# A change to a kernel

A Trainium2 kernel in raw Bass. Each change is traced through the code before it is run; then its result is given, and at the end why.

## The inputs

From the reference program:

~~~python
D_MODEL = 1024
BATCH = 1
SEQ = 1024
DEPTH = 2
RET_HEADS = 4
RET_DK = 128
RET_DV = 256
RET_CHUNK = 128
RET_THETA = 10000.0
DIL_HEADS = 8
DIL_HD = 64
DIL_PAIRS = ((128, 1), (512, 4), (2048, 16))
DIL_BLOCK = 128
ROPE_THETA = 500000.0
ROPE_DIMS = DIL_HD // 4
GDN_HEADS = 8
GDN_DK = 128
GDN_DV = 128
GDN_CHUNK = 64
GDN_CONV = 4
D_FF = 2816
FFN_CONV = 3
DN_ALPHA = (2.0 * DEPTH) ** 0.25
DN_BETA = (8.0 * DEPTH) ** -0.25
EPS = 1e-5
N_EVEN = (DEPTH + 1) // 2
N_ODD = DEPTH // 2
RET_QK_W = RET_HEADS * RET_DK
RET_V_W = RET_HEADS * RET_DV
DIL_W = DIL_HEADS * DIL_HD
EV_IN = 2 * RET_QK_W + 2 * RET_V_W + 3 * DIL_W
EV_MIX = RET_V_W + DIL_W
GDN_W = GDN_HEADS * GDN_DK
OD_IN = 4 * GDN_W + 2 * GDN_HEADS
kernel_name = "hybrid_retention_dilated_gdn_deepnorm"
F32 = jnp.float32
_drawn_inputs = setup_inputs
def setup_inputs(seed: int = 0) -> dict:
    key = jax.random.key(seed)
    ks = jax.random.split(key, 20)
    nrm = lambda kk, shape, scale: jax.random.normal(kk, shape, F32) * scale
    x = nrm(ks[0], (BATCH, SEQ, D_MODEL), 1.0)
    start = jax.random.randint(ks[1], (BATCH, 1), 0, 4096, dtype=jnp.int32)
    positions = start + jnp.arange(SEQ, dtype=jnp.int32)[None, :]
    ev_w_in = nrm(ks[2], (N_EVEN, D_MODEL, EV_IN), D_MODEL ** -0.5)
    ev_w_out = nrm(ks[3], (N_EVEN, EV_MIX, D_MODEL), EV_MIX ** -0.5 * DN_BETA)
    od_w_in = nrm(ks[4], (N_ODD, D_MODEL, OD_IN), D_MODEL ** -0.5)
    od_conv_w = nrm(ks[5], (N_ODD, GDN_CONV, 3 * GDN_W), GDN_CONV ** -0.5)
    od_a_log = jnp.log(jax.random.uniform(ks[6], (N_ODD, GDN_HEADS), F32, 1.0, 16.0))
    dt = jnp.exp(jax.random.uniform(ks[7], (N_ODD, GDN_HEADS), F32, math.log(1e-3), math.log(1e-1)))
    od_dt_bias = dt + jnp.log(-jnp.expm1(-dt))
    od_norm_w = 1.0 + nrm(ks[8], (N_ODD, GDN_DV), 0.02)
    od_w_out = nrm(ks[9], (N_ODD, GDN_W, D_MODEL), GDN_W ** -0.5 * DN_BETA)
    ffn_w_up = nrm(ks[10], (DEPTH, D_MODEL, 2 * D_FF), D_MODEL ** -0.5)
    ffn_conv_w = nrm(ks[11], (DEPTH, FFN_CONV, 2 * D_FF), FFN_CONV ** -0.5)
    ffn_conv_b = nrm(ks[12], (DEPTH, 2 * D_FF), 0.01)
    ffn_w_down = nrm(ks[13], (DEPTH, D_FF, D_MODEL), D_FF ** -0.5 * DN_BETA)
    ln1_g = 1.0 + nrm(ks[14], (DEPTH, D_MODEL), 0.02)
    ln1_b = nrm(ks[15], (DEPTH, D_MODEL), 0.01)
    ln2_g = 1.0 + nrm(ks[16], (DEPTH, D_MODEL), 0.02)
    ln2_b = nrm(ks[17], (DEPTH, D_MODEL), 0.01)
    return {"x": x, "positions": positions, "ev_w_in": ev_w_in, "ev_w_out": ev_w_out,
            "od_w_in": od_w_in, "od_conv_w": od_conv_w, "od_a_log": od_a_log,
            "od_dt_bias": od_dt_bias, "od_norm_w": od_norm_w, "od_w_out": od_w_out,
            "ffn_w_up": ffn_w_up, "ffn_conv_w": ffn_conv_w, "ffn_conv_b": ffn_conv_b,
            "ffn_w_down": ffn_w_down, "ln1_g": ln1_g, "ln1_b": ln1_b,
            "ln2_g": ln2_g, "ln2_b": ln2_b}
def setup_inputs(seed=0):
    import zlib
    import numpy as np
    out = dict(_drawn_inputs(seed))
    spreads = {}
    factors = {'od_norm_w': 24.525, 'ffn_conv_b': 8.0, 'ln1_b': 3.571, 'ln2_b': 3.768}
    for name, (base, spread) in spreads.items():
        noise = np.random.default_rng([zlib.crc32(name.encode()), seed]).standard_normal(out[name].shape)
        drawn = base * np.exp(spread * noise) if base else spread * noise
        out[name] = __import__('jax').numpy.asarray(drawn.astype(out[name].dtype))
    for name, factor in factors.items():
        out[name] = (out[name] * factor).astype(out[name].dtype)
    return out
~~~

## The kernel

This version passes the check below. Parts that the changes do not touch are left out, as marked.

~~~python
from contextlib import ExitStack
import numpy as np
import concourse.bass as bass
import concourse.mybir as mybir
from concourse.alu_op_type import AluOpType as ALU
P = 128
SEQ = 1024
D = 1024
TT = SEQ // P
KD = D // P
NB = 512
HALF_T = TT // 2
# ... lines 13 to 38 left out
    def sbuf(self, name, shape, dt=F32, side=None):
        return self.ctx.enter_context(self.nc.sbuf_tensor(f"{self.prefix}_{name}", shape, dt, side=side))
    def psum(self, name, shape, dt=F32):
        return self.ctx.enter_context(self.nc.psum_tensor(f"{self.prefix}_{name}", shape, dt))
    def sem(self, name):
        self.sems.append(self.nc.alloc_semaphore(name=f"{self.prefix}_{name}"))
        return self.sems[-1]
# ... lines 46 to 74 left out
        for sem in self.w_in[:len(self.sources)]:
# ... lines 76 to 131 left out
class Late:
    FIRST = 6
    def __init__(self, y, gain_b, bias_b, stats, mean_var, rstd, power, ident, out, hi, raw, total, half=False):
        self.total, self.blocks = total, (1,) if half else (0, 1)
        self.y, self.gain_b, self.bias_b, self.stats, self.mean_var = y, gain_b, bias_b, stats, mean_var
        self.rstd, self.power, self.ident, self.out, self.hi, self.raw = rstd, power, ident, out, hi, raw
# ... lines 138 to 176 left out
    def copy(self, act):
        for t in range(self.FIRST, TT):
            tok = slice(t * P, (t + 1) * P)
            turned = self.place(t).rearrange("p (k t) -> p k t", t=P)
            act.wait_ge(self.turned, t - self.FIRST + 1)
            act.copy(self.hi[:, :, tok], turned).then_inc(self.hi_copied, 1)
            act.copy(self.raw[:, :, tok], turned).then_inc(self.raw_copied, 1)
# ... lines 184 to 245 left out
        H = GDN_HEADS
# ... lines 247 to 257 left out
        H = GDN_HEADS
        sc.sbuf("first_chunk", [P, 10 * H * P + (LEVELS + 1) * BLK])
    def load_decay(self, sp, gc_rows):
        H = GDN_HEADS
# ... lines 262 to 270 left out
def project_tokens(nc, name, xhi, xlo, w, n_tiles, out, x_dram=None, beside=None, func=ACT.Copy,
                   stored=None, first=None, places=None):
    with ExitStack() as ctx:
        sc = Scope(nc, ctx, name)
# ... lines 275 to 298 left out
        def half(h):
# ... lines 300 to 304 left out
        def _(sp):
# ... lines 306 to 310 left out
            def load_x(h, k):
                sp.dma_start(x_raw[:, k, half(h)], x_dram[:, k, half(h)]).then_inc(x_in[h][k], 16)
# ... lines 313 to 327 left out
        def _(act):
# ... lines 329 to 331 left out
            def split_x(h, k):
                act.wait_ge(x_in[h][k], 16)
                act.copy(xhi[:, k, half(h)], x_raw[:, k, half(h)]).then_inc(x_hi_ready, 1)
# ... lines 335 to 370 left out
        def _(dve):
            def split_x(h, k):
                dve.wait_ge(x_hi_ready, h * KD + k + 1)
                dve.tensor_tensor(xlo[:, k, half(h)], x_raw[:, k, half(h)], f32(xhi[:, k, half(h)]),
# ... lines 375 to 432 left out
        sc = Scope(nc, ctx, name)
# ... lines 434 to 747 left out
def ffn_up(nc, kept, xhi, xlo, x_raw, w_raw, w, taps_dram, h_dram, h_stored, first, places, following, rows, ident, late=None):
# ... lines 749 to 753 left out
        sc = Scope(nc, ctx, kept.prefix + "_tiles")
# ... lines 755 to 762 left out
        bank = acc[:].rearrange("p s g (f t) -> p (s g f) t", f=2)
# ... lines 764 to 1167 left out
def project_out(nc, name, a, k_tiles, w, resid, gain, bias, ident, out, hi=None, place=None,
                first=None, following=None, rows=None, a_stored=None, lead=None, raw=None, spread=False, more=None):
    with ExitStack() as ctx:
        sc = Scope(nc, ctx, name)
# ... lines 1172 to 1540 left out
def project_blocks(nc, name, w, resid, gain, bias, out, one, first, rows, a_stored, lead, lent, space=None, turning=None):
# ... lines 1542 to 1548 left out
    with ExitStack() as ctx:
        sc = Scope(nc, ctx, name)
# ... lines 1551 to 1588 left out
        LEFT, RIGHT = slice(0, NB), slice(NB, 2 * NB)
# ... lines 1590 to 1624 left out
        def tile(n, t):
            half, cols = ((1, LEFT), (0, RIGHT), (0, LEFT), (0, LEFT), (0, RIGHT), (1, LEFT), (1, RIGHT))[n]
            return y[:, HALF_T * half + t, cols]
# ... lines 1628 to 1926 left out
        if turning:
            return Late(y, gain_b, bias_b, stats, mean_var, rstd, power, ident, out, hi, raw, bank(P3, HALF_T - 1), half=True)
def block_half(sc, name, part, side=None):
    held = sc.sbuf(name, [P, KF // 2, HALF], side=side)
    return held, [sc.sbuf(f"own_{part}_{half}", [P, 2, HALF], F32R, side=side) for half in ("hi", "lo")]
def project_heads(nc, name, a, w, resid, gain, bias, ident, out, hi, raw, place, first, following, held, a_held):
# ... lines 1933 to 1936 left out
    with ExitStack() as ctx:
        sc = Scope(nc, ctx, name)
# ... lines 1939 to 1973 left out
        def half(step):
# ... lines 1975 to 2005 left out
        def _(act):
            def split_a(step):
# ... lines 2008 to 2011 left out
                act.copy(a_hi[:, step % 2], a[:, step % KD, half(step)]).then_inc(a_hi_done, 1)
# ... lines 2013 to 2092 left out
        def _(dve):
            dve.memset(power[:], -0.5).then_inc(power_set, 1)
            def split_a(step):
                dve.wait_ge(a_hi_done, step + 1)
                dve.tensor_tensor(a_lo[:, step % 2], a[:, step % KD, half(step)], f32(a_hi[:, step % 2]), ALU.subtract
# ... lines 2098 to 2159 left out
def inverse_frequencies():
    def steps(theta, n_rot):
        half = np.arange(n_rot // 2, dtype=np.float32)
        return np.power(np.float32(theta), -half * np.float32(2) / np.float32(n_rot))
# ... lines 2164 to 2221 left out
    return mask.astype(np.float32), np.concatenate([xi, zeta], 1).astype(np.float32), [float(x) for x in np.exp(P * lg)]
# ... lines 2223 to 2236 left out
def retention(nc, hp, hp_stored, mask_dram, chunk_decay, ident, cos, sin, a, dil_q, dil_k, chunk):
    H, W = RET_HEADS, RET_HEADS * RET_DK
# ... lines 2239 to 2242 left out
    with ExitStack() as ctx:
        sc = Scope(nc, ctx, "ret")
# ... lines 2245 to 2260 left out
        bank = sc.psum("bank", [P, 8, NB])
        t_ps = bank[:, 0:3].rearrange("p b n -> p (b n)").rearrange("p (h t) -> p h t", t=P)
# ... lines 2263 to 2399 left out
        def _(pe):
# ... lines 2401 to 2404 left out
            def output(n):
                pe.wait_ge(y_done, 8 + 4 * n + 4)
                for c in range(2 * H):
                    mm = pe.transpose(t_ps[:, c], y[:, c // 2, (c % 2) * P:(c % 2 + 1) * P], ident[:])
                mm.then_inc(y_turned, 1)
            def body(n, s, prev, one, two):
                if not prev:
                    keep_busy(pe, t_ps[:, 0], ident, 4)
# ... lines 2413 to 2415 left out
                for h in range(2 * H):
                    pe.transpose(t_ps[:, h], rot[s][:, h], ident[:])
                pe.wait_ge(scaled_done, 2 + n + 1)
                for h in range(H):
                    mm = pe.transpose(t_ps[:, 2 * H + h], scaled[:, h], ident[:])
# ... lines 2421 to 2433 left out
                if not prev:
                    keep_busy(pe, t_ps[:, 2 * H], ident, 14)
                pe.wait_ge(qk_rot, 2 + 2 * n + 2)
                for c in range(NBH // 4):
                    mm = pe.transpose(t_ps[:, 2 * H + c], small[:, s, c * P:(c + 1) * P], ident[:])
# ... lines 2439 to 2453 left out
            keep_busy(pe, t_ps[:, 2 * H], ident, 38)
            output(TT - 1)
            keep_busy(pe, t_ps[:, 2 * H], ident, 8)
        @block.scalar
        def _(act):
# ... lines 2459 to 2463 left out
            def output(n):
                act.wait_ge(y_turned, 1 + n + 1)
                act.copy(a[:, 0:2 * H, ds(n * P, P)], t_ps[:, 0:2 * H]).then_inc(y_copied, 1)
            def body(n, s, prev, one, two):
# ... lines 2468 to 2472 left out
                act.copy(feat[:], t_ps).then_inc(feat_ready, 1)
                act.wait_ge(dq_turned, n + 1)
                act.mul(dil_q[:, :, ds(n * P, P)], t_ps[:, 2 * H:3 * H], DIL_HD ** -0.5).then_inc(dq_copied, 1)
# ... lines 2476 to 2515 left out
def dilated(nc, hp, masks, ident, parts, q_t, k_t, a):
    V0 = RET_IN + 2 * DIL_W
    H, K0 = DIL_HEADS, RET_HEADS * RET_DV // P
# ... lines 2519 to 2521 left out
    with ExitStack() as ctx:
        sc = Scope(nc, ctx, "dil")
# ... lines 2524 to 2538 left out
        bank = sc.psum("bank", [P, 8, NB])
# ... lines 2540 to 2628 left out
        def _(pe):
# ... lines 2630 to 2643 left out
            def turn_probs(u, high):
                for h in range(H // 2):
                    for b in range(0 if has_before(u) else 1, 2):
                        mm = pe.transpose(pt_ps[:, 2 * h + b], probs[:, u % 2, high * (H // 2) + h, b * P:(b + 1) * P],
                                          ident[:])
                mm.then_inc(pt_high if high else pt_low, 1)
# ... lines 2650 to 2687 left out
        def _(act):
            def exps(u, high):
                for h in range(H // 2 * high, H // 2 * (high + 1)):
# ... lines 2691 to 2694 left out
            def copy_probs(u, high):
                act.wait_ge(pt_high if high else pt_low, u + 1)
                half = slice(H, 2 * H) if high else slice(0, H)
                act.copy(own(probs_t[:, half], has_before(u)), own(pt_ps, has_before(u))
                         ).then_inc(high_copied if high else low_copied, 1)
# ... lines 2700 to 2705 left out
            for u in range(UNITS):
                for high in range(2):
                    copy_probs(u, high)
                    if u + 1 < UNITS:
                        exps(u + 1, high)
# ... lines 2711 to 2717 left out
        def _(dve):
            def maxima(u):
# ... lines 2720 to 2725 left out
                for h in range(H):
# ... lines 2727 to 2731 left out
                    if h % 4 == 3:
                        half = slice(h - 3, h + 1)
                        dve.wait_ge(maxed, 8 * u + h + 1)
                        dve.tensor_scalar(neg_peak[:, u % 2, half], peak[:, u % 2, half], -1.0, None, ALU.mult
# ... lines 2736 to 2804 left out
def conv_tokens(nc, name, xhi, xlo, x_raw, w_raw, w, taps_dram, ident, n_tiles, feat, out, sumsq, first, places, following, stored, late):
# ... lines 2806 to 2814 left out
    with ExitStack() as ctx:
        sc = Scope(nc, ctx, name)
# ... lines 2817 to 2824 left out
        bank = sc.psum("acc", [P, BANKS, HALF])
# ... lines 2826 to 2904 left out
        def _(pe):
# ... lines 2906 to 2953 left out
            low, high = range(KH), range(KH, KD)
# ... lines 2955 to 2974 left out
            whole_part(1, 0, 1, low, True, False)
            whole_part(1, 0, 0, range(KD), True, True)
            mm = whole_part(1, 0, 1, high, False, True)
            mm.then_inc(whole_done, 1)
            pe.wait_ge(evicted, 1)
            mm = whole_part(1, 1, 1, low, True, False)
            mm.then_inc(early_done, 1)
            whole_part(1, 1, 0, range(KD), True, True)
            mm = whole_part(1, 1, 1, high, False, True)
# ... lines 2984 to 3265 left out
        sc = Scope(nc, ctx, name)
# ... lines 3267 to 3441 left out
def project_decay(sc, lent, xhi, xlo, w_dram, a_log, dt_bias, upper, ident, gates, sumsq, gc_rows):
    H = GDN_HEADS
# ... lines 3444 to 3455 left out
    half = sc.sbuf("half", [P, TT, H])
    both = lent[0][:, 0:TT * 4 * H].rearrange("p (t h) -> p t h", t=TT)
# ... lines 3458 to 3522 left out
    def lengths(pool):
        pool.memset(half[:], 0.5).then_inc(len_step, 1)
        pool.tensor_scalar(k_len[:], k_sumsq, 1e-6, None, ALU.add).then_inc(len_step, 1)
        pool.wait_ge(len_step, 2)
        pool.tensor_tensor(k_len[:], k_len[:], half[:], ALU.pow).then_inc(len_step, 1)
# ... lines 3528 to 3540 left out
        step(dve.memset(c_next[:], 0.0))
        dve.wait_ge(shared_done, 1)
        dve.tensor_copy(shared, lent[0][0:4 * H]).then_inc(shared_copied, 1)
        dve.wait_ge(shared_copied, 1)
        dve.wait_ge(rows_done, 1)
        dve.tensor_tensor(rows[:, HALF:SEQ], lent[1][0:4 * H], shared, ALU.add).then_inc(rows_copied, 1)
        dve.wait_ge(rows_done, 2)
        dve.tensor_copy(rows[:, 0:HALF], lent[0][0:4 * H]).then_inc(rows_copied, 1)
        dve.wait_ge(projected, 1)
        dve.tensor_copy(acc[:], both[:, :, 0:2 * H]).then_inc(joined, 1)
        dve.wait_ge(joined, 1)
        dve.tensor_tensor(acc[:], acc[:], both[:, :, 2 * H:4 * H], ALU.add).then_inc(joined, 1)
        dve.wait_ge(joined, 2)
        step(dve.tensor_tensor(t[4][:], acc[:, :, H:2 * H], dt[:].unsqueeze(1).broadcast_to([P, TT, H]), ALU.add))
        step(dve.tensor_scalar(t[1][:], t[4][:], -1.0, None, ALU.mult))
        step(dve.tensor_tensor(t[1][:], t[1][:], t[4][:], ALU.min))
        step(dve.tensor_copy(t[0][:], acc[:, :, 0:H]))
        dve.wait_ge(a_step, 2)
        step(dve.tensor_scalar(t[2][:], t[1][:], 1.0, None, ALU.add))
        step(dve.tensor_scalar(t[5][:], t[2][:], -1.0, None, ALU.add))
        step(dve.tensor_scalar(t[6][:], t[5][:], 0.0, None, ALU.is_equal))
        step(dve.tensor_tensor(t[5][:], t[5][:], t[6][:], ALU.add))
        step(dve.reciprocal(t[5][:], t[5][:]))
        dve.wait_ge(a_step, 4)
        step(dve.tensor_tensor(t[3][:], t[3][:], t[5][:], ALU.mult))
        step(dve.tensor_tensor(t[3][:], t[3][:], t[6][:], ALU.add))
        step(dve.tensor_tensor(t[3][:], t[3][:], t[1][:], ALU.mult))
        step(dve.tensor_scalar(t[4][:], t[4][:], 0.0, None, ALU.max))
        step(dve.tensor_tensor(t[4][:], t[4][:], t[3][:], ALU.add))
        step(dve.tensor_tensor(t[4][:], t[4][:], rate[:].unsqueeze(1).broadcast_to([P, TT, H]), ALU.mult))
        step(dve.tensor_scalar(g[:], t[4][:], -1.0, None, ALU.mult))
        step(dve.tensor_scalar(t[7][:], t[0][:], 1.0, None, ALU.add))
        dve.reciprocal(beta[:], t[7][:]).then_inc(split, 1)
    def chunk_sums(dve):
        def step(op):
            count[0] += 1
            op.then_inc(d_step, 1)
            dve.wait_ge(d_step, count[0])
        dve.wait_ge(summed, 1)
        step(dve.tensor_copy(gc[:].rearrange("p t h -> p (t h)"), sums))
        dve.tensor_copy(exp_all[:].rearrange("p t h -> p (t h)"), whole).then_inc(split, 1)
        step(dve.tensor_tensor(exp_rest[:].rearrange("p t h -> p (t h)"), whole,
                               gc[:].rearrange("p t h -> p (t h)"), ALU.subtract))
        step(dve.tensor_copy(turned_gc[:], turned_sums))
        step(dve.tensor_scalar(c[:], k_sumsq, 1e-6, None, ALU.add))
        step(dve.reciprocal(c[:], c[:]))
        dve.wait_ge(split, 4)
        step(dve.tensor_tensor(c[:], c[:], beta[:], ALU.mult))
    return Beside(loads=loads, act_early=split_hi, dve_early=split_lo, pe_early=project, pe_between=turn,
                  dve_mid=gate_steps, dve_late=chunk_sums, act_mid=exponentials, act_late=chunk_exponentials, pe_halfway=sum_chunks, pool=lengths)
LEVELS = 6
BLK = P // 2
def delta_constants():
    i = np.arange(P)
    upper = (i[None, :] >= i[:, None]).astype(np.float32)
    r, j = i[:, None] % BLK, np.arange(BLK)[None, :]
    first = -((r // 2 == j // 2) & (r < j)).astype(np.float32)
    unit = (r == j).astype(np.float32)
    joins = []
    for level in range(1, LEVELS):
        b = 2 ** level
        joins.append((r // (2 * b) == j // (2 * b)) & (r % (2 * b) >= b) & (j % (2 * b) < b))
    return upper, np.stack([first, unit]), np.stack(joins).astype(np.float32)
def delta_rule(nc, feat, kv, gc_rows, gate_dram, norm_w, upper, ident, gates, gate_stored, kv_stored, a, following, chunk):
    H = GDN_HEADS
    HG = H // 2
    LV = 2 * LEVELS
    JV = 2 * (LEVELS - 1)
    beta, g, gc, exp_rest, exp_all, c, cc, k_len, q_eps = gates
    gate_stores = 16 * (GDN_W // NB) + 16
    with ExitStack() as ctx:
        sc = Scope(nc, ctx, "gdn")
        chunk.place(sc)
        x, x_t, gc_row, first, joins = chunk.x, chunk.x_t, chunk.gc_row, chunk.first, chunk.joins
        xt_blk = sc.sbuf("xt_blk", [P, 2, H, BLK])
        x_blk = sc.sbuf("x_blk", [P, H, BLK])
        t_m = sc.sbuf("t_m", [P, H, BLK])
        u = sc.sbuf("u", [P, H, P])
        v_new = sc.sbuf("v_new", [P, H, P])
        gate = sc.sbuf("gate", [P, 2, H, P])
# ... lines 3621 to 3626 stand in the diff
        k_et = sc.sbuf("k_et", [P, H, P])
        q_et = sc.sbuf("q_et", [P, 2, H, P])
        first_c = sc.sbuf("first_c", [P, H, BLK])
        unit_c = sc.sbuf("unit_c", [P, H, BLK])
        xt = sc.sbuf("xt", [P, H, P])
        state = sc.sbuf("state", [P, 2, H, P])
        state_d = sc.sbuf("state_d", [P, H, P])
        y = sc.sbuf("y", [P, H, P])
        squares = sc.sbuf("squares", [P, H, P])
        gated = sc.sbuf("gated", [P, H, P])
        weight = sc.sbuf("weight", [P, P])
        hidden = sc.sbuf("hidden", [P, P])
        neg_gc = sc.sbuf("neg_gc", [P, TT, H])
        power = sc.sbuf("power", [P, H])
        o_sumsq = sc.sbuf("o_sumsq", [P, H])
        o_norm = sc.sbuf("o_norm", [P, H])
        warm = sc.sbuf("warm", [P, 1])
# ... lines 3644 to 3659 stand in the diff
        tiles_seen = sc.sem("tiles_seen")
        t_done, tm_done = sc.sem("t_done"), sc.sem("tm_done")
        d_done, xt_done, x_joined = sc.sem("d_done"), sc.sem("xt_done"), sc.sem("x_joined")
        xt_zeroed, xt_placed = sc.sem("xt_zeroed"), sc.sem("xt_placed")
        k_d_done, v_s_done = sc.sem("k_d_done"), sc.sem("v_s_done")
        k_et_done, q_et_done = sc.sem("k_et_done"), sc.sem("q_et_done")
        ks_done, u_done = sc.sem("ks_done"), sc.sem("u_done")
        v_done, v_copied = sc.sem("v_done"), sc.sem("v_copied")
        kv_done, state_done, state_d_done = sc.sem("kv_done"), sc.sem("state_done"), sc.sem("state_d_done")
        o_done, y_copied = sc.sem("o_done"), sc.sem("y_copied")
        o_squared, o_summed, o_norm_step = sc.sem("o_squared"), sc.sem("o_summed"), sc.sem("o_norm_step")
        weighted, gated_done, y_done = sc.sem("weighted"), sc.sem("gated_done"), sc.sem("y_done")
        y_turned, out_copied = sc.sem("y_turned"), sc.sem("out_copied")
        block = ctx.enter_context(nc.Block())
        def per_head(ap, width=P):
            return ap.unsqueeze(2).broadcast_to([ap.shape[0], ap.shape[1], width])
        def heads(ap):
            return ap.unsqueeze(1).broadcast_to([ap.shape[0], H, ap.shape[-1]])
        def group(ap, q):
            return ap[:, q * HG:(q + 1) * HG]
        def in_group(q):
            return range(q * HG, (q + 1) * HG)
        @block.sync
        def _(sp):
            def load_turned(m):
                s = m % 2
                if m > 1:
                    sp.wait_ge(decay_cut, m - 1)
                    sp.wait_ge(exp_row_done, m - 1)
                sp.dma_start(gc_row[:, s].rearrange("p h t -> p (h t)"),
                             gc_rows[m * H:(m + 1) * H].rearrange("(a h) t -> a (h t)", a=1).broadcast_to([P, H * P])
                             ).then_inc(gc_in[s], 16)
                if m > 1:
                    sp.wait_ge(kk_done, 2 * (m - 1))
                    sp.wait_ge(qk_done, 2 * (m - 1))
                    sp.wait_ge(k_et_done, m - 1)
                    sp.wait_ge(q_et_done, m - 1)
                sp.dma_start(x_t[:, s], feat[:, :, m * P:(m + 1) * P].rearrange("h d t -> d h t")).then_inc(x_t_in[s], 16)
            def load_rows(m):
                s = m % 2
                if m > 1:
                    sp.wait_ge(k_d_done, H * (m - 1))
                    sp.wait_ge(v_s_done, H * (m - 1))
                sp.dma_start(x[:, s].rearrange("p h d -> p (h d)"), kv[m]).then_inc(x_in[s], 16)
            def load_gate(m):
                if m > 1:
                    sp.wait_ge(gated_done, m - 1)
                sp.dma_start(gate[:, m % 2].rearrange("p h d -> p (h d)"), gate_dram[m * P:(m + 1) * P, :]
                             ).then_inc(gate_in[m % 2], 16)
            sp.dma_start(weight[:], norm_w.broadcast_to([P, P])).then_inc(weight_in, 16)
            load_turned(1)
            load_rows(1)
            following.load(sp)
            for h in range(2):
                sp.wait_ge(gate_stored[h], gate_stores)
            for m in range(2, TT):
                load_gate(m - 2)
                load_turned(m)
                load_rows(m)
            load_gate(TT - 2)
            load_gate(TT - 1)
        @block.tensor
        def _(pe):
            def kk(m, q):
                pe.wait_ge(x_t_in[m % 2], 16 * (m // 2) + 16)
                if m > 0:
                    pe.wait_ge(u_done, 2 * (m - 1) + q + 1)
                for h in in_group(q):
                    mm = pe.matmul(c_ps[q][:, h % HG], x_t[:, m % 2, H + h], x_t[:, m % 2, H + h], start=True, stop=True)
                mm.then_inc(kk_done, 1)
            def qk(m, q):
                if m == 1:
                    pe.wait_ge(attn_done, q + 1)
                if m > 1:
                    pe.wait_ge(y_copied, 2 * (m - 2) + q + 1)
                for h in in_group(q):
                    mm = pe.matmul(d4_ps[q][:, h % HG], x_t[:, m % 2, H + h], x_t[:, m % 2, h], start=True, stop=True)
                mm.then_inc(qk_done, 1)
            def first_x(m):
                pe.wait_ge(start_done, m + 1)
                if m > 0:
                    pe.wait_ge(x_joined, JV * m)
# ... lines 3742 to 3766 stand in the diff
                pe.wait_ge(tm_done, LV * n + 2 * (l - 1) + q + 1)
                if l == 1:
                    pe.wait_ge(x_copied, 2 * n + 2)
                    if n > 0:
                        pe.wait_ge(v_copied, 2 * (n - 1) + q + 1)
                else:
                    pe.wait_ge(xt_done, LV * n + 2 * (l - 2) + q + 1)
                if l == LEVELS and n + 1 < TT:
                    pe.wait_ge(x_copied, 2 * (n + 1) + q + 1)
                pe.sem_inc(tiles_seen, 1)
                for h in in_group(q):
                    if l == LEVELS:
                        mm = pe.matmul(d_ps[q][low, h % HG], t_m[high, h], xt_blk[high, s, h], start=True, stop=True)
# ... lines 3780 to 3787 stand in the diff
                pe.wait_ge(state_done, max(2, 2 * n + q + 1))
                if n > 1:
                    pe.wait_ge(out_copied, n - 1)
                else:
                    pe.wait_ge(b_done, 2 * n + q + 1)
                for h in in_group(q):
                    mm = pe.matmul(c_ps[q][:, h % HG], k_et[:, h], state[:, n % 2, h], start=True, stop=True)
                mm.then_inc(ks_done, 1)
            def outputs(n, q):
                s = n % 2
                pe.wait_ge(q_et_done, n + 1)
                pe.wait_ge(attn_done, 2 * n + q + 1)
                pe.wait_ge(v_copied, 2 * n + q + 1)
                if n + 1 < TT:
                    pe.wait_ge(state_done, 2 + 2 * n + q + 1)
                else:
                    pe.wait_ge(y_copied, 2 * (n - 1) + q + 1)
                for h in in_group(q):
                    pe.matmul(d4_ps[q][:, h % HG], q_et[:, s, h], state[:, s, h], start=True, stop=False)
                    mm = pe.matmul(d4_ps[q][:, h % HG], attn[:, s, h], v_new[:, h], start=False, stop=True)
                mm.then_inc(o_done, 1)
            def new_values(n, q):
                pe.wait_ge(u_done, 2 * n + q + 1)
                pe.wait_ge(xt_zeroed, 1)
                pe.wait_ge(xt_placed, 2 * n + 2)
                pe.wait_ge(xt_done, LV * n + LV - 2 + q + 1)
                for h in in_group(q):
                    mm = pe.matmul(v_ps[q][:, h % HG], xt[:, h], u[:, h], start=True, stop=True)
                mm.then_inc(v_done, 1)
            def turn_out(n):
                pe.wait_ge(y_done, H * (n + 1))
                if n + 2 < TT:
                    pe.wait_ge(b_done, 2 * (n + 2) + 2)
                elif n + 2 == TT:
                    pe.wait_ge(u_done, 2 * TT)
                else:
                    pe.wait_ge(out_copied, TT - 1)
                for h in range(H):
                    mm = pe.transpose(c_both[:, h], gated[:, h], ident[:])
                mm.then_inc(y_turned, 1)
            def key_values(n, q):
                pe.wait_ge(k_d_done, H * (n + 1))
                pe.wait_ge(v_copied, 2 * n + q + 1)
                pe.wait_ge(attn_done, 2 * (n + 1) + q + 1)
                for h in in_group(q):
                    mm = pe.matmul(d4_ps[q][:, h % HG], k_d[:, n % 2, h], v_new[:, h], start=True, stop=True)
                mm.then_inc(kv_done, 1)
            for q in range(2):
                kk(0, q)
            for q in range(2):
                qk(0, q)
            keep_busy(pe, fours[0][:, 0], ident, 56)
            first_x(0)
            for q in range(2):
                products_b(0, 1, q)
            for n in range(TT):
                more = n + 1 < TT
                if n > 0:
                    for q in range(2):
                        key_values(n - 1, q)
                for l in range(1, LEVELS + 1):
                    if l > 1:
                        for q in range(2):
                            products_b(n, l, q)
                    if l == 2:
                        k_state(n, 1)
                    if l == 3 and n > 0:
                        outputs(n - 1, 1)
                    if l == 4 and more:
                        kk(n + 1, 1)
                    if l == 5 and more:
                        qk(n + 1, 1)
                    if l == LEVELS and more:
                        first_x(n + 1)
                    for q in range(2):
                        products_x(n, l, q)
                    if l == 1:
                        k_state(n, 0)
                    if l == 2 and n > 0:
                        outputs(n - 1, 0)
                    if l == 3 and more:
                        kk(n + 1, 0)
                    if l == 4 and more:
                        qk(n + 1, 0)
                    if l == LEVELS and n > 0:
                        turn_out(n - 1)
                for q in range(2):
                    new_values(n, q)
                if more:
                    for q in range(2):
                        products_b(n + 1, 1, q)
            for q in range(2):
                outputs(TT - 1, q)
            keep_busy(pe, fours[0][:, 0], ident, 60)
            turn_out(TT - 1)
            keep_busy(pe, fours[0][:, 0], ident, 8)
        @block.scalar
        def _(act):
            def decays(m):
                s = m % 2
                act.wait_ge(gc_in[s], 16 * (m // 2) + 16)
                act.wait_ge(decay_cut, m + 1)
                for h in range(H):
                    act.activation(decay[:, h], decay[:, h], ACT.Exp, bias=neg_gc[:, m, h:h + 1]).then_inc(decay_exp, 1)
                if m > 0:
                    act.wait_ge(k_et_done, m)
                    act.wait_ge(q_et_done, m)
                act.activation(exp_row[:], gc_row[:, s], ACT.Exp).then_inc(exp_row_done, 1)
            def copy_y(n):
                for q in range(2):
                    act.wait_ge(o_done, 2 * n + q + 1)
                    if q == 0 and n > 0:
                        act.wait_ge(gated_done, n)
                        act.wait_ge(o_squared, n)
                    act.copy(group(y, q), d4_ps[q]).then_inc(y_copied, 1)
                act.wait_ge(y_copied, 2 * n + 2)
                if n > 0:
                    act.wait_ge(o_summed, n)
                act.activation(squares[:], y[:], ACT.Square, scale=GDN_DV ** -0.5).then_inc(o_squared, 1)
            def fade_state(n):
                act.wait_ge(state_done, 2 + 2 * n)
                for h in range(H):
                    act.activation(state_d[:, h], state[:, n % 2, h], ACT.Copy, scale=exp_all[:, n, h:h + 1]).then_inc(state_d_done, 1)
            def scale_values(m):
                act.wait_ge(x_in[m % 2], 16 * (m // 2) + 16)
                if m > 0:
                    act.wait_ge(u_done, 2 * m)
                for h in range(H):
                    act.activation(v_s[:, h], x[:, m % 2, H + h], ACT.Copy, scale=k_len[:, m, h:h + 1]).then_inc(v_s_done, 1)
            def scale_rows(m):
                if m > 1:
                    act.wait_ge(kv_done, 2 * (m - 1))
                for h in range(H):
                    act.activation(k_d[:, m % 2, h], x[:, m % 2, h], ACT.Copy, scale=exp_rest[:, m, h:h + 1]).then_inc(k_d_done, 1)
            def finish_outputs(n):
                act.wait_ge(gated_done, n + 1)
# ... lines 3924 to 3929 stand in the diff
                    act.wait_ge(v_done, 2 * n)
                for half in (low, high):
                    act.copy(xt[half, :, half], xt_blk[half, n % 2]).then_inc(xt_placed, 1)
            def copy_v(n):
                if n > 0:
                    act.wait_ge(kv_done, 2 * n)
                    act.wait_ge(o_done, 2 * n)
                for q in range(2):
                    act.wait_ge(v_done, 2 * n + q + 1)
                    act.copy(group(v_new, q), v_ps[q]).then_inc(v_copied, 1)
            def copy_x(m):
                if m > 0:
                    act.wait_ge(t_done, LV * m)
                for q in range(2):
                    act.wait_ge(x_done, 2 * m + q + 1)
                    act.copy(group(x_blk, q), first_ps[q]).then_inc(x_copied, 1)
            def copy_out(n):
                act.wait_ge(y_turned, n + 1)
                act.copy(a[:, 0:H, n * P:(n + 1) * P], c_both).then_inc(out_copied, 1)
            act.activation(warm[:], exp_rest[:, 0, 0:1], ACT.Exp)
# ... lines 3950 to 3955 stand in the diff
                more = n + 1 < TT
                if more:
                    decays(n + 1)
                    fade_state(n)
                if n > 0:
                    copy_y(n - 1)
                if more:
                    scale_values(n + 1)
# ... lines 3964 to 3969 stand in the diff
                copy_v(n)
                if n > 0:
                    copy_out(n - 1)
            following.split_hi(act)
            copy_y(TT - 1)
            finish_outputs(TT - 1)
            copy_out(TT - 1)
        @block.vector
        def _(dve):
            dve.tensor_scalar(neg_gc[:], gc[:], -1.0, None, ALU.mult).then_inc(consts_set, 1)
            dve.memset(power[:], -0.5).then_inc(consts_set, 1)
            dve.tensor_scalar(hidden[:], upper[:], HIDDEN, -HIDDEN, ALU.mult, ALU.add).then_inc(consts_set, 1)
            dve.memset(xt[high, :, low], 0.0).then_inc(xt_zeroed, 1)
            for q in range(2):
                dve.memset(group(state[:, 0], q), 0.0).then_inc(state_done, 1)
            def decayed_keys(m, q):
# ... lines 3986 to 3992 stand in the diff
                if m > 1:
                    dve.wait_ge(o_done, 2 * (m - 1))
                dve.tensor_tensor(group(attn[:, m % 2], q), d4_ps[q], group(decay, q), ALU.mult).then_inc(attn_done, 1)
            def mask_products(n, l, q):
                dve.wait_ge(t_done, LV * n + 2 * (l - 1) + q + 1)
                if l == LEVELS:
                    dve.tensor_scalar(group(t_m[high], q), t_ps[q][high], -1.0, None, ALU.mult).then_inc(tm_done, 1)
                else:
                    dve.tensor_tensor(group(t_m, q), t_ps[q], joins[:, l - 1].unsqueeze(1).broadcast_to([P, HG, BLK]),
                                      ALU.mult).then_inc(tm_done, 1)
            def join(n, l, q):
                s = n % 2
                dve.wait_ge(d_done, LV * n + 2 * (l - 1) + q + 1)
                if l == LEVELS:
                    if n > 0:
                        dve.wait_ge(v_done, 2 * n)
                    dve.tensor_copy(group(xt[low, :, high], q), d_ps[q][low]).then_inc(xt_done, 1)
                else:
                    dve.tensor_tensor(group(xt_blk[:, s], q), group(xt_blk[:, s], q), d_ps[q], ALU.subtract).then_inc(xt_done, 1)
                    dve.tensor_tensor(group(x_blk, q), group(x_blk, q), e_ps[q], ALU.subtract).then_inc(x_joined, 1)
            def rests(n, q):
                dve.wait_ge(ks_done, 2 * n + q + 1)
                dve.wait_ge(v_s_done, H * (n + 1))
                if n > 0:
                    dve.wait_ge(v_done, 2 * n)
                dve.tensor_tensor(group(u, q), group(v_s, q), c_ps[q], ALU.subtract).then_inc(u_done, 1)
            def next_state(n, q):
                dve.wait_ge(kv_done, 2 * n + q + 1)
                dve.wait_ge(state_d_done, H * (n + 1))
                if n > 0:
                    dve.wait_ge(o_done, 2 * n)
                dve.tensor_tensor(group(state[:, 1 - n % 2], q), group(state_d, q), d4_ps[q], ALU.add).then_inc(state_done, 1)
            def sum_outputs(n):
                dve.wait_ge(o_squared, n + 1)
                if n > 0:
                    dve.wait_ge(o_norm_step, 2 * n)
                dve.tensor_reduce(o_sumsq[:], squares[:], AX.X, ALU.add).then_inc(o_summed, 1)
            for q in range(2):
                decayed_keys(0, q)
            for q in range(2):
                decayed_queries(0, q)
            dve.wait_ge(consts_in, 32)
            for n in range(TT):
                more = n + 1 < TT
                for l in range(1, LEVELS + 1):
                    for q in range(2):
                        mask_products(n, l, q)
                    if l == 1 and n > 0:
                        for q in range(2):
                            next_state(n - 1, q)
                    if l == 2:
                        rests(n, 1)
                    if l == 4 and more:
                        decayed_keys(n + 1, 0)
                    if l == 5 and more:
                        decayed_queries(n + 1, 0)
                    if l == LEVELS and more:
                        decayed_queries(n + 1, 1)
                    for q in range(2):
                        join(n, l, q)
                    if l == 1:
                        rests(n, 0)
                    if l == 3 and n > 0:
                        sum_outputs(n - 1)
                    if l == 4 and more:
                        decayed_keys(n + 1, 1)
            following.split_lo(dve)
            sum_outputs(TT - 1)
        @block.gpsimd
        def _(pool):
            def cut_decay(m):
                pool.wait_ge(gc_in[m % 2], 16 * (m // 2) + 16)
                if m > 0:
                    pool.wait_ge(b_done, 2 * m)
                    pool.wait_ge(attn_done, 2 * m)
                pool.tensor_tensor(decay[:], gc_row[:, m % 2], heads(hidden[:]), ALU.add).then_inc(decay_cut, 1)
            def diagonals(m):
                if m > 0:
                    pool.wait_ge(start_done, m)
                pool.tensor_tensor(first_c[:], heads(first[:, 0]), per_head(cc[:, m], BLK), ALU.mult).then_inc(diag_done, 1)
# ... lines 4073 to 4083 left out
            def start(m):
                s = m % 2
                pool.wait_ge(b_done, 2 * m + 2)
# ... lines 4087 to 4095 left out
                for i, half in enumerate((low, high)):
                    pool.tensor_tensor(xt_blk[half, s], b_mat[half, s, :, half], first_c[half], ALU.mult).then_inc(first_done, 1)
                    pool.wait_ge(first_done, 2 * m + i + 1)
                pool.tensor_tensor(xt_blk[:, s], xt_blk[:, s], unit_c[:], ALU.add).then_inc(start_done, 1)
# ... lines 4100 to 4158 left out
        sc = Scope(nc, ctx, name)
# ... lines 4160 to 4169 left out
        sc = Scope(nc, ctx, name)
# ... lines 4171 to 4177 left out
        sc = Scope(nc, ctx, name)
# ... lines 4179 to 4186 left out
        sc = Scope(nc, ctx, name)
# ... lines 4188 to 4196 left out
        sc = Scope(nc, ctx, name)
# ... lines 4198 to 4202 left out
        sc = Scope(nc, ctx, name)
# ... lines 4204 to 4219 left out
        ident = top.sbuf("ident", [P, P])
# ... lines 4221 to 4249 left out
        hi, lo, more = split_operand(x_ctx, "ffn0_x", True)
# ... lines 4251 to 4351 left out
~~~

## The check

Each version is built for the chip and then run in the instruction-level simulator with its race detector on. The run must end, and the outputs must be finite and agree with the reference within bounds. A version can fail by a data race, a semaphore race, a deadlock, NaN or inf, wrong values, a read of memory that it has not written, or a refusal by the build. The simulator fills memory that was never written with NaN and refuses most reads of bytes that still belong to an earlier tile. The race detector takes semaphore waits and drains, with what follows from them, as order. Queue order serves between TensorE's matmuls and transposes, except in the row-tile case below; on another engine it does not order a compute instruction's write after an earlier compute instruction's read, whatever the distance. It also counts as data races, when nothing orders them, two engines on one PSUM bank and 32-partition quadrant, reads included; two matmuls from different row tiles of one tiling mode into one bank and quadrant; and two Pool instructions in which different Q7 cores both read or both write the same 16 partitions, the cores being counted from each operand's start partition. A wait on an engine's compute instruction covers its earlier compute instructions. Most reads of SBUF or PSUM bytes last written under another tensor's name are refused, padding included.

## Change 1, to the kernel above

~~~diff
--- before.py
+++ after.py
@@ -3621,6 +3621,7 @@
         exp_row = sc.sbuf("exp_row", [P, H, P])
         decay = sc.sbuf("decay", [P, H, P])
         b_mat = sc.sbuf("b_mat", [P, 2, H, P])
+        b_across = sc.sbuf("b_across", [P, 2, H, P])
         attn = sc.sbuf("attn", [P, 2, H, P])
         k_d = sc.sbuf("k_d", [P, 2, H, P])
         v_s = sc.sbuf("v_s", [P, H, P])
@@ -3644,16 +3645,18 @@
         bank = sc.psum("bank", [P, 8, NB])
         fours = [bank[:, i].rearrange("p (h t) -> p h t", t=P) for i in range(8)]
         halves = bank[:].rearrange("p b (e h t) -> p b e h t", h=HG, t=BLK)
-        t_ps, d_ps, e_ps, first_ps = ([halves[:, b + q, e] for q in range(2)] for b, e in ((0, 0), (2, 0), (2, 1), (2, 1)))
+        t_ps, d_ps, e_ps, first_ps = ([halves[:, b + q, e] for q in range(2)] for b, e in ((0, 0), (2, 0), (0, 1), (2, 1)))
         v_ps, c_ps, d4_ps = fours[2:4], fours[4:6], fours[6:8]
         c_both = bank[:, 4:6].rearrange("p b (h t) -> p (b h) t", t=P)
         low, high = slice(0, BLK), slice(BLK, P)
+        halves_across = ((low, high), (high, low))
         weight_in = sc.sem("weight_in")
         consts_set = sc.sem("consts_set")
         consts_in, x_in, x_t_in, gc_in = chunk.consts_in, chunk.x_in, chunk.x_t_in, chunk.gc_in
         gate_in = [sc.sem(f"gate_in{s}") for s in range(2)]
         decay_cut, decay_exp, exp_row_done = sc.sem("decay_cut"), sc.sem("decay_exp"), sc.sem("exp_row_done")
         kk_done, b_done = sc.sem("kk_done"), sc.sem("b_done")
+        b_moved = sc.sem("b_moved")
         qk_done, attn_done = sc.sem("qk_done"), sc.sem("attn_done")
         diag_done, first_done, start_done = sc.sem("diag_done"), sc.sem("first_done"), sc.sem("start_done")
         x_done, x_copied = sc.sem("x_done"), sc.sem("x_copied")
@@ -3742,25 +3745,25 @@
                 pe.sem_inc(tiles_seen, 1)
                 for q in range(2):
                     for h in in_group(q):
-                        for half in (low, high):
-                            mm = pe.matmul(first_ps[q][half, h % HG], xt_blk[half, m % 2, h], ident[half, half], start=True, stop=True)
+                        for half, across in halves_across:
+                            mm = pe.matmul(first_ps[q][across, h % HG], xt_blk[half, m % 2, h], ident[half, half], start=True, stop=True)
                     mm.then_inc(x_done, 1)
             def products_b(n, l, q):
                 if l == 1:
                     pe.wait_ge(x_copied, 2 * n + q + 1)
-                    pe.wait_ge(b_done, 2 * n + q + 1)
+                    pe.wait_ge(b_moved, 4 * n + 2 * q + 2)
                     if n > 0:
                         pe.wait_ge(tm_done, LV * n)
                 else:
                     pe.wait_ge(x_joined, JV * n + 2 * (l - 2) + q + 1)
                 pe.sem_inc(tiles_seen, 1)
-                b = b_mat[:, n % 2]
+                b = b_across[:, n % 2]
                 for h in in_group(q):
                     if l == LEVELS:
-                        mm = pe.matmul(t_ps[q][high, h % HG], b[low, h, high], x_blk[low, h], start=True, stop=True)
+                        mm = pe.matmul(t_ps[q][high, h % HG], b[high, h, high], x_blk[high, h], start=True, stop=True)
                     else:
-                        for half in (low, high):
-                            mm = pe.matmul(t_ps[q][half, h % HG], b[half, h, half], x_blk[half, h], start=True, stop=True)
+                        for half, across in halves_across:
+                            mm = pe.matmul(t_ps[q][half, h % HG], b[across, h, half], x_blk[across, h], start=True, stop=True)
                 mm.then_inc(t_done, 1)
             def products_x(n, l, q):
                 s = n % 2
@@ -3780,8 +3783,8 @@
                     else:
                         for half in (low, high):
                             pe.matmul(d_ps[q][half, h % HG], t_m[half, h], xt_blk[half, s, h], start=True, stop=True)
-                        for half in (low, high):
-                            mm = pe.matmul(e_ps[q][half, h % HG], xt_blk[half, s, h], t_m[half, h], start=True, stop=True)
+                        for half, across in halves_across:
+                            mm = pe.matmul(e_ps[q][across, h % HG], xt_blk[half, s, h], t_m[half, h], start=True, stop=True)
                 mm.then_inc(d_done, 1)
             def k_state(n, q):
                 pe.wait_ge(k_et_done, n + 1)
@@ -3924,6 +3927,13 @@
                 act.wait_ge(o_norm_step, 2 * n + 2)
                 for h in range(H):
                     act.activation(gated[:, h], gated[:, h], ACT.Copy, scale=o_norm[:, h:h + 1]).then_inc(y_done, 1)
+            def move_blocks(m):
+                if m > 1:
+                    act.wait_ge(t_done, LV * (m - 1))
+                for q in range(2):
+                    act.wait_ge(b_done, 2 * m + q + 1)
+                    act.copy(group(b_across[high, m % 2], q), group(b_mat[low, m % 2], q)).then_inc(b_moved, 1)
+                    act.copy(group(b_across[low, m % 2], q)[:, :, high], group(b_mat[high, m % 2], q)[:, :, high]).then_inc(b_moved, 1)
             def place_blocks(n):
                 act.wait_ge(xt_done, LV * n + LV - 2)
                 if n > 0:
@@ -3950,6 +3960,7 @@
             act.wait_ge(consts_set, 1)
             decays(0)
             scale_values(0)
+            move_blocks(0)
             copy_x(0)
             scale_rows(0)
             for n in range(TT):
@@ -3964,6 +3975,8 @@
                     scale_rows(n + 1)
                 if n > 0:
                     finish_outputs(n - 1)
+                if more:
+                    move_blocks(n + 1)
                 place_blocks(n)
                 if more:
                     copy_x(n + 1)
@@ -3986,7 +3999,8 @@
                 dve.wait_ge(kk_done, 2 * m + q + 1)
                 dve.wait_ge(decay_exp, H * (m + 1))
                 if m > 1:
-                    dve.wait_ge(t_done, LV * (m - 1))
+                    dve.wait_ge(b_moved, 4 * (m - 1))
+                    dve.wait_ge(start_done, m - 1)
                 dve.tensor_tensor(group(b_mat[:, m % 2], q), c_ps[q], group(decay, q), ALU.mult).then_inc(b_done, 1)
             def decayed_queries(m, q):
                 dve.wait_ge(qk_done, 2 * m + q + 1)
~~~

### Trace

1. Hunks in order.
 - `b_across` `[P, 2, H, P]` is new: 8 KiB per partition.
 - `e_ps` goes from banks 2 and 3 (upper half) to banks 0 and 1 (upper half). `halves_across` and semaphore `b_moved` are new.
 - `first_x` writes the opposite partition half of `first_ps`.
 - `products_b` waits on `b_moved` in place of `b_done` and reads `b_across` with swapped `x_blk` halves.
 - `products_x` writes `e_ps` to the opposite half.
 - `move_blocks` is added on ACT: before `copy_x(0)`, and in each trip but the last before `place_blocks(n)`.
 - `decayed_keys` waits on `b_moved` and `start_done` in place of `t_done`.

2. Is the algebra the same? `first_ps[q][across]` comes from `xt_blk[half]`, and `copy_x` copies all partitions, so the new `x_blk[across]` holds the old `x_blk[half]`. `e_ps[across]` is swapped too, so the `x_blk` minus `e_ps` in `join` stays consistent. `products_b` needs `b_across[across, h, half]` to equal the old `b_mat[half, h, half]`.
 - half = low: `b_across[high] = b_mat[low]`, all columns.
 - half = high: `b_across[low][:, :, high] = b_mat[high][:, :, high]`.
 - Level 6: `b[high, h, high]` is the old `b_mat[low, h, high]`, and `x_blk[high]` is the old low half.
 
 All three products keep their values, and `t_ps` and `d_ps` keep their places.

3. Is anything read unwritten? `b_across[low, :, :, low]` is never written. Low-partition reads take `half` = high columns only, and level 6 reads high partitions. Nothing reaches the unwritten quarter.

4. Operand legality. Each matmul has both operands on one partition half (`b_across[across]` with `x_blk[across]`, `xt_blk[half]` with `ident[half, half]` or `t_m[half]`). Outputs start at 0 or 64, as tiles (0,64) and (64,0). The unchanged level-6 `d_ps[q][low, ...]` from `t_m[high, h]` already uses (64,0). The ACT copies take 64 partitions from start 0 to start 64 and back; the Trainium skill's Vector page models inputs and outputs with separate start quadrants, but for ScalarE the skill does not state the rule for such a shift. Small doubt remains.

5. `b_moved` counts. Four increments per chunk, all on ACT, in order q0, q0, q1, q1. `products_b(n, 1, q)` waits for 4n + 2q + 2: 2 and 4 for n = 0, 14 and 16 for n = 3, 30 and 32 for n = 7. Each is exactly the second copy of that group, so no other increment can meet the wait early.

6. Reuse of `b_across`. `move_blocks(m)` overwrites slot m % 2, last read by `products_b(m-2, ...)`. It waits `t_done` ≥ 12(m-1); for m = 2 that is 12, all of chunk 0, and for m = 7 it is 72, chunks 0 to 5. Ordered.

7. Reuse of `b_mat`. `decayed_keys(m)` writes slot m % 2. Its readers for chunk m-2 are `move_blocks(m-2)` and the pool's `start(m-2)`. The wait 4(m-1) covers moves 0 to m-2 (m = 2: 4), and `start_done` ≥ m-1 covers `start(0)` to `start(m-2)`. PE no longer reads `b_mat` in the printed code.
 Did the removed `t_done` carry another order, such as the reuse of `xt_blk` by `start(m)`? `decayed_keys(m)` follows `mask_products(m-1, 1..4, q)` on DVE, each having waited for a later `t_done`; those later waits cover PE's chunk m-2. Some lines of `start` are left out, but this carried order is no weaker.

8. Did dropping `b_done` from PE expose `c_ps`? `k_state(n, q)` for n > 1 waits only `out_copied` and others, and needs DVE to have read banks 4 and 5 in `decayed_keys(n, q)`. `products_b(n, 1, q)` ran earlier on PE and waited for `b_moved`, whose copy followed `act.wait_ge(b_done, 2 * m + q + 1)`. The order follows transitively.

9. Banks 0 and 1: PE against DVE. `products_x(n, l, q)` now writes `e_ps` in bank q, where DVE was reading `t_ps`; it waits `tm_done` for exactly (n, l, q), after that read. `join(n, l, q)` reads `e_ps` after `d_done`. The next writer of bank q is `products_b(n, l+1, q)`, waiting `x_joined` 10n + 2(l-1) + q + 1, which is posted by the `e_ps` read itself. For l = 6 no `e_ps` is written, and `products_b(n+1, 1, q)` waits for all 12(n+1) of `tm_done`. While DVE is on bank 1, PE may be on bank 0, which is no conflict. ACT does not touch these banks in the printed loop.

10. Does `start=True` for `e_ps` damage `t_ps` in the same bank? The PSUM page of the Trainium skill says that it clears written-bits and not data. Every matmul here has start and stop, so no open sum shares the bank.

11. Row tiles into one bank and quadrant.
 - Banks 0 and 1, levels 1 to 5: `t_ps` and `e_ps` both map row 64 to partitions 0-63 and row 0 to 64-127, so they agree.
 - Level 6: `t_ps[high]` comes from row 64, against earlier row 0 writes in quadrants 2 and 3. `x_joined` for level 5 comes after `d_done`, so those matmuls have completed. The following `products_b(n+1, 1, q)` writes the high half from row 0 after `tm_done`, hence after level 6.
 - Banks 2 and 3: `first_x(n+1)` crosses halves while `d_ps` of level 5 did not. `pe.wait_ge(x_joined, JV * m)` waits for all ten joins of chunk n. `products_x(n, 6, q)` waits `x_copied` 2(n+1) + q + 1, and `products_x(n+1, 1, q)` waits `x_copied` 2(n+1) + 2.
 
 Moving `e_ps` out of banks 2 and 3 is what avoids opposite mappings within one `products_x`.

12. Deadlock? In trip n ACT stands in `move_blocks(n+1)` until `b_done` 2n + 4, from `decayed_keys(n+1, 1)` at the end of DVE level 4. That needs `kk(n+1, 1)` on PE at level 4, `decay_exp` (from `decays(n+1)` earlier in the trip), `b_moved` 4n (moves 0 to n-1, earlier trips) and `start_done` n. `kk` needs `u_done` 2n + 2, so `ks_done` and `v_s_done`; `k_state(n, ...)` needs `out_copied` n-1, posted in trip n-1. `sum_outputs(n-1)` needs `o_squared` from `copy_y(n-1)`, earlier on ACT. Nothing up to there needs `place_blocks(n)`, `copy_x(n+1)` or `copy_v(n)`: those serve level 6, `new_values(n)` and later. At the start, `move_blocks(0)` needs `decays(0)` and `kk(0, q)`, both earlier. In trip 7 `more` is false and no move is issued. No cycle.

13. Space. The printed `gdn` tensors come to about 113 KiB with `b_across`, the chunk to 41.75 KiB, and `a` probably 32 KiB. What `following` and the callers hold is in lines left out, so the total cannot be formed. This is the main open point along with one added semaphore.

14. Weighing: no printed line gives a fault. The riskiest new access is `e_ps` sharing banks 0 and 1 with `t_ps`, closed by `tm_done` before the write and by `x_joined` before the next `products_b`. Next is level 6 changing row tile, closed by the same `x_joined` wait. The forecast is a pass, with a residual risk of space at the build.

Verdict before the run: it passes the check (chance of passing: 83 in 100).

### Result

The version passed the check. It also gave the right result on a Trainium2 chip.

## Why change 1 passed

A near version failed with a data race:

~~~text
PsumBankConflict: PSUM bank conflict (core 0): PE WRITE(gdn_bank) and the earlier DVE READ(gdn_bank) both use PSUM bank 0, partitions 64-95, and nothing orders them: the earlier instruction is DVE instruction #2158 and engine PE is only synchronized with DVE instructions through #2157.
[cut]
~~~

From that version to this one:

~~~diff
--- before.py
+++ after.py
@@ -3646,5 +3646,5 @@
         fours = [bank[:, i].rearrange("p (h t) -> p h t", t=P) for i in range(8)]
         halves = bank[:].rearrange("p b (e h t) -> p b e h t", h=HG, t=BLK)
-        t_ps, d_ps, e_ps, first_ps = ([halves[:, b + q, e] for q in range(2)] for b, e in ((0, 0), (2, 0), (0, 1), (0, 1)))
+        t_ps, d_ps, e_ps, first_ps = ([halves[:, b + q, e] for q in range(2)] for b, e in ((0, 0), (2, 0), (0, 1), (2, 1)))
         v_ps, c_ps, d4_ps = fours[2:4], fours[4:6], fours[6:8]
         c_both = bank[:, 4:6].rearrange("p b (h t) -> p (b h) t", t=P)
~~~

The easiest place to break is `first_x(n+1)`. PE issues it at level 6, after `products_b(n, 6, q)` has written `t_ps` in banks 0 and 1, and before `products_x`, whose `tm_done` wait would cover DVE's reads of them. It waits only for `start_done` and `pe.wait_ge(x_joined, JV * m)`, which reaches the last level-5 `join`.

The tuple entry `(2, 1)` keeps `first_ps` in banks 2 and 3. There DVE's last reads are the level-5 joins, which that wait covers, and `products_x(n, 6, q)` waits for `x_copied` before writing there.

The near version had `(0, 1)` for `first_ps`. After the last `join(n, 5, 1)` DVE's next instruction is `mask_products(n, 6, 0)`, reading `t_ps[0][high]`: bank 0, partitions 64-127. The first matmul of `first_x` writes bank 0's high half. So #2157 is likely that join's `x_joined` instruction and #2158 that mask; the message names no source line, but its bank, its partitions and the one-instruction gap fit.

The deciding rule, from the check and the PSUM page: two engines on one bank and quadrant need an order, even at different columns. `e_ps` may share bank 0 because its writer waits on `tm_done`.

The trace in hindsight. The forecast was right. Step 11 decided it for `first_x`: it keeps that write in banks 2 and 3 behind `x_joined`, ten joins per chunk, and `x_copied` before the next writers. Step 9 did so for `e_ps`, with `tm_done` before the write and `x_joined` before the next `products_b`. No step that the verdict rests on proved false, though step 4's tile list leaves out (64,64), which `products_b` now uses at level 6 (row 64 to `t_ps[high]`, as step 11 says). Recounted: `b_moved` 14 and 16 for n = 3, 30 and 32 for n = 7; `t_done` 72 for m = 7; 113 KiB printed and 41.75 KiB for the chunk.

Step 13 rested on left-out lines, and its "probably 32 KiB" for `a` was a guess; the build settles that space sufficed. The chip's right result settles step 4's doubt about the ACT copies between start partitions 0 and 64.

To carry over. When a PSUM view moves to another bank, check for every writer of that view that its waits cover the other engines' last reads of that bank, not just of the same columns. Here `x_joined` covers the joins on banks 2 and 3, but not the level-6 mask read on banks 0 and 1.
